# A change to a kernel

A Trainium2 kernel in raw Bass. Each change is traced through the code before it is run; then its result is given, and at the end why.

## The inputs

From the reference program:

~~~python
D_MODEL = 1024
BATCH = 1
SEQ = 512
DEPTH = 2
N_A_LAYERS = DEPTH // 2
N_B_LAYERS = DEPTH - N_A_LAYERS
N_HEADS = 8
A_HEAD_DIM = 64
A_QK_WIDTH = N_HEADS * 2 * A_HEAD_DIM
A_V_WIDTH = N_HEADS * 2 * A_HEAD_DIM
B_GROUPS = ((128, 1), (512, 4), (2048, 16))
B_NUM_GROUPS = len(B_GROUPS)
B_HEAD_DIM = 64
B_QK_WIDTH = B_NUM_GROUPS * N_HEADS * B_HEAD_DIM
B_OUT_WIDTH = N_HEADS * B_HEAD_DIM
Q_BLOCK = 128
REL_BUCKETS = 32
REL_MAX_EXACT = 16
REL_MAX_DIST = 2048
MOE_GROUPS = 4
MOE_EXPERTS_PER_GROUP = 8
MOE_EXPERTS = MOE_GROUPS * MOE_EXPERTS_PER_GROUP
MOE_TOP_K = 2
MOE_HIDDEN = 512
MOE_BLOCK = 128
EPS = 1e-6
kernel_name = 'hybrid_yoco_diffattn_dilated_hmoe'
_drawn_inputs = setup_inputs
def setup_inputs(seed: int = 0) -> dict:
    key = jax.random.key(seed)
    ks = jax.random.split(key, 28)
    D = D_MODEL
    def nrm(k, shape, scale):
        return jax.random.normal(k, shape, jnp.float32) * scale
    def gain(k, shape):
        return 1.0 + 0.02 * jax.random.normal(k, shape, jnp.float32)
    return {
        'x': nrm(ks[0], (BATCH, SEQ, D), 1.0),
        'c': nrm(ks[1], (BATCH, D), 1.0),
        'rel_bias': nrm(ks[2], (REL_BUCKETS, N_HEADS), 0.5),
        'ada_w': nrm(ks[3], (DEPTH, D, 6 * D), 0.02),
        'ada_b': nrm(ks[4], (DEPTH, 6 * D), 0.02),
        'norm_attn': gain(ks[5], (DEPTH, D)),
        'norm_ffn': gain(ks[6], (DEPTH, D)),
        'a_w_qkv': nrm(ks[7], (N_A_LAYERS, D, 2 * A_QK_WIDTH + A_V_WIDTH), D ** -0.5),
        'a_q_norm': gain(ks[8], (N_A_LAYERS, A_HEAD_DIM)),
        'a_k_norm': gain(ks[9], (N_A_LAYERS, A_HEAD_DIM)),
        'a_lambda': nrm(ks[10], (N_A_LAYERS, 4, A_HEAD_DIM), 0.1),
        'a_subln': gain(ks[11], (N_A_LAYERS, 2 * A_HEAD_DIM)),
        'a_w_o': nrm(ks[12], (N_A_LAYERS, A_V_WIDTH, D), A_V_WIDTH ** -0.5),
        'kv_norm': gain(ks[13], (D,)),
        'kv_ada_w': nrm(ks[14], (D, 2 * D), 0.02),
        'kv_ada_b': nrm(ks[15], (2 * D,), 0.02),
        'kv_w': nrm(ks[16], (D, 2 * B_QK_WIDTH), D ** -0.5),
        'kv_k_norm': gain(ks[17], (B_NUM_GROUPS, B_HEAD_DIM)),
        'b_w_q': nrm(ks[18], (N_B_LAYERS, D, B_QK_WIDTH), D ** -0.5),
        'b_q_norm': gain(ks[19], (N_B_LAYERS, B_NUM_GROUPS, B_HEAD_DIM)),
        'b_w_o': nrm(ks[20], (N_B_LAYERS, B_OUT_WIDTH, D), B_OUT_WIDTH ** -0.5),
        'moe_w_group': nrm(ks[21], (DEPTH, D, MOE_GROUPS), D ** -0.5),
        'moe_b_group': nrm(ks[22], (DEPTH, MOE_GROUPS), 0.01),
        'moe_w_expert': nrm(ks[23], (DEPTH, D, MOE_EXPERTS), D ** -0.5),
        'moe_b_expert': nrm(ks[24], (DEPTH, MOE_EXPERTS), 0.01),
        'moe_w_gate': nrm(ks[25], (DEPTH, MOE_EXPERTS, D, MOE_HIDDEN), D ** -0.5),
        'moe_w_up': nrm(ks[26], (DEPTH, MOE_EXPERTS, D, MOE_HIDDEN), D ** -0.5),
        'moe_w_down': nrm(ks[27], (DEPTH, MOE_EXPERTS, MOE_HIDDEN, D), MOE_HIDDEN ** -0.5),
    }
def setup_inputs(seed=0):
    import zlib
    import numpy as np
    out = dict(_drawn_inputs(seed))
    spreads = {}
    factors = {'norm_attn': 7.802,
     'a_q_norm': 8.0,
     'a_k_norm': 6.35,
     'a_subln': 3.907,
     'kv_norm': 8.0,
     'kv_ada_b': 6.49,
     'kv_k_norm': 8.0,
     'b_q_norm': 8.0,
     'moe_b_group': 3.868,
     'moe_b_expert': 5.536}
    for name, (base, spread) in spreads.items():
        noise = np.random.default_rng([zlib.crc32(name.encode()), seed]).standard_normal(out[name].shape)
        drawn = base * np.exp(spread * noise) if base else spread * noise
        out[name] = jnp.asarray(drawn.astype(out[name].dtype))
    for name, factor in factors.items():
        out[name] = (out[name] * factor).astype(out[name].dtype)
    return out
~~~

## The kernel

This version passes the check below. Parts that the changes do not touch are left out, as marked.

~~~python
import math
from contextlib import ExitStack
import numpy as np
import concourse.bass as bass
from concourse import mybir
F32 = mybir.dt.float32
I32 = mybir.dt.int32
ALU = mybir.AluOpType
ACT = mybir.ActivationFunctionType
AX = mybir.AxisListType
ds = bass.ds
P = 128
D = 1024
S = 512
LAYERS = 2
KC = D // P
TC = S // P
H = 8
DH = 64
GROUPS = 3
# ... lines 21 to 28 left out
HALF = 512
# ... lines 30 to 34 left out
C_KEY, C_THR, C_NUM, C_MEAN, C_EPS, C_32 = 556, 588, 610, 642, 770, 771
C_KCOL, C_NCOL, C_SEL, C_END = 772, 773, 774, 810
M_BAND, M_SAME, M_FLIP, M_END = 0, 128, 256, 384
V_C, V_NA, V_KN, V_KAB = 0, 8, 24, 32
V_QG, V_KG, V_SUB, V_BQ, V_BK = 48, 49, 50, 51, 54
# ... lines 40 to 105 left out
ORDER, SLOT = block_order()
LAST_IN_5 = max(i for i in range(MOE_BLOCKS) if i % HOMES[0] == 5)
AT = {b: n for n, b in enumerate(ORDER)}
# ... lines 109 to 149 left out
        self.eng, self.sem, self.base, self.n, self.it, self.per = eng, sem, 0, 0, 0, 0
# ... lines 151 to 161 left out
        self.sem, self.base = sem, base
    def __call__(self, value):
        return self.sem, value + self.base
def program(nc, t, const, masks, buckets, out):
    with ExitStack() as ctx:
# ... lines 167 to 175 left out
        HT = sb("HT", [P, KC * S])
# ... lines 177 to 179 left out
        C = sb("C", [P, C_END])
# ... lines 181 to 190 left out
        small = sb("small", [P, 48])
# ... lines 192 to 200 left out
        psum = ctx.enter_context(nc.psum_tensor("psum", [P, 8 * 512], F32))
        bank = [psum[:, 512 * i:512 * (i + 1)] for i in range(8)]
# ... lines 203 to 208 left out
        ht3 = HT[:, :].rearrange("p (k s) -> p k s", k=KC)
# ... lines 210 to 226 left out
        counts = dict(
            ss_ready=TC, rms_arg=TC, rms_root=TC, xn_ready=TC, xt_pe=KC, ht_ready=KC,
            proj_pe=UNITS0, proj_free=UNITS0, sq_ready=16, ms_pe=16, q_root=16, qk_pe=0, qk_t=0,
            s_pe=STEPS0, logits=STEPS0, exps=STEPS0, probs=STEPS0, pt_pe=STEPS0, pt=STEPS0,
            o_pe=STEPS0, o_out=STEPS0, sub_arg=4, sub_root=4, sub_ready=4, ot_pe=H, ot_ready=H,
            wo_pe=2 * TC, y_added=2 * TC, x_re_in=16, diag=2, gate_pe=2, gate_row=4,
# ... lines 233 to 266 left out
        stat_pe, w_arg, w_exp, share, share_pe, o_t = (sem("stat_pe"), sem("w_arg"), sem("w_exp"), sem("share"),
                                                       sem("share_pe"), sem("o_t"))
# ... lines 269 to 277 left out
        sm = [dict(**{n: Signal(sems[n], l * k) for n, k in counts.items()},
# ... lines 279 to 287 left out
        def out_unit(l, u):
            return divmod(u, TC) if l == 0 else divmod(u, 2)[::-1]
# ... lines 290 to 296 left out
        def slot3(n, k=KC):
            return slot(n).rearrange("p (k m) -> p k m", k=k)
        def arrived(eng, n):
            eng.wait_ge(w_in[SLOT[n]], ARRIVED[n])
# ... lines 301 to 317 left out
        def _(sp):
            def used(n):
# ... lines 320 to 325 left out
                elif kind == "wo":
                    sp.wait_ge(*s["wo_pe"](TC * (i + 1) if l == 0 else 2 * TC))
                elif kind == "v" and l == 0:
                    sp.wait_ge(*s["proj_pe"](UNIT_AT["v", i, 3] + 1))
                elif kind == "v":
                    sp.wait_ge(*s["proj_pe"](TC * (i + 1)))
                elif kind == "kq" and l == 0:
                    sp.wait_ge(*s["proj_pe"](UNIT_AT["q", 2 * i + 1] + 1))
                elif kind == "kq":
                    sp.wait_ge(*s["qk_pe"](6 * (2 * (i // GROUPS) + 1) + 2 * (i % GROUPS) + 2))
# ... lines 336 to 340 left out
            def load(n, src, k=KC):
                slot_free(n)
                sp.dma_start(slot3(n, k), src).then_inc(w_in[SLOT[n]], 16)
# ... lines 344 to 347 left out
            def rows_back(l):
                for b in range(2):
                    sp.wait_ge(*sm[l]["scat"][b](turns["scat"][b]))
                sp.wait_ge(*sm[l]["xr_pe"](2 * NB))
                for c in range(TC):
                    if c == 2:
                        sp.wait_ge(*sm[l]["gu_pe"](2 * NB))
                    elif c == 3:
                        sp.wait_ge(*sm[l]["row_add"](1))
                    sp.dma_start(back_at(c).rearrange("p (k n) -> p k n", k=2), rows_of(l, c)).then_inc(rows_in[c], 16)
            for l in range(LAYERS):
# ... lines 359 to 382 left out
                for i, (p, kind, half) in enumerate(MOE_ORDER):
# ... lines 384 to 386 left out
                    elif kind == "g":
                        if not ranked:
                            sp.wait_ge(*sm[l]["eid_ready"](1))
# ... lines 390 to 392 left out
                    if l == 1 and i == 2:
                        sp.wait_ge(*sm[1]["qk_pe"](N_TILES))
                    elif l == 1 and i == 3:
                        sp.wait_ge(*sm[1]["s_pe"](N_STEPS))
                    elif l == 1 and i == 4:
                        sp.wait_ge(*sm[1]["pt_pe"](N_STEPS))
                    if i == 5:
                        sp.wait_ge(*sm[l]["gath"][0](16))
                    if SLOT[m + i] == RING and PREVIOUS[m + i] is None or l == 1 and i == 5:
                        if l == 0:
                            sp.wait_ge(t1_copy, 3)
                        sp.wait_ge(*sm[l]["xn_out"](16))
                        sp.wait_ge(*sm[l]["route_pe"](2))
                    elif l == 1 and i == 6:
                        sp.wait_ge(*sm[1]["y_added"](2 * TC))
                        sp.wait_ge(*sm[1]["gate_pe"](2))
# ... lines 409 to 415 left out
                with sp.If(most > 0):
                    sp.wait_ge(*sm[l]["dn_pe"](2 * NB))
                    for b in range(OV_ROUNDS):
                        with sp.Fori(0, E) as e:
# ... lines 420 to 422 left out
                            sp.dma_start(slot3(0, 4), g).then_inc(ov[l]["w"].sem, 16)
                            sp.dma_start(slot3(1, 4), u).then_inc(ov[l]["w"].sem, 16)
                            sp.dma_start(slot3(2, 4), d).then_inc(ov[l]["w"].sem, 16)
# ... lines 426 to 432 left out
            for c in range(TC):
                sp.wait_ge(*sm[1]["x_new"](c + 1))
# ... lines 435 to 437 left out
        def _(pool):
# ... lines 439 to 449 left out
            pool.dma_start(fb_d, W[0:H, 0:FALL]).then_inc(fb_out, 16)
            pool.wait_ge(fb_out, 16)
            arrived(pool, AT["kq", 0, 0])
            hankel = bass.AP(fb_d.tensor, 0, [[1, P], [FALL, H], [1, S]])
            pool.dma_start(V[:, 0:H * S].rearrange("p (h s) -> p h s", h=H), hankel).then_inc(hank_in, 16)
            for l in range(LAYERS):
                s, o = sm[l], ov[l]
# ... lines 457 to 471 left out
                for j in range(2):
                    pool.dma_start(rw3[:, j::2, 0:NG], t["moe_w_group"][l].rearrange("(a p j) n -> j p a n", p=P, j=2)[j]).then_inc(s["rw_in"].sem, 16)
                for j in range(2):
                    pool.dma_start(rw3[:, j::2, NG:NR], t["moe_w_expert"][l].rearrange("(a p j) n -> j p a n", p=P, j=2)[j]).then_inc(s["rw_in"].sem, 16)
# ... lines 476 to 481 stand in the diff
                pool.wait_ge(*s["g_zero"](1))
                clear_rows(s["ys_clear"].sem)
                pool.wait_ge(*s["xn2"](TC))
                pool.dma_start(xn_d[l].rearrange("(c p) n -> p c n", p=P), xn3).then_inc(s["xn_out"].sem, 16)
                pool.wait_ge(*s["xn_out"](16))
                if l == 0:
                    pool.wait_ge(*s["xt2_pe"](KC))
                    pool.dma_start(XN[:, 0:3 * P], masks).then_inc(t1_in, 16)
                    hankel4 = bass.AP(fb_d.tensor, FDIST, [[1, P], [FALL, H], [1, P]])
                    pool.dma_start(XN[:, 1024:1024 + H * P].rearrange("p (h s) -> p h s", h=H), hankel4).then_inc(t1_in, 16)
# ... lines 492 to 497 left out
                def scatter(rows, b, signal):
                    pool.indirect_dma_start(ys_d[l], bass.IndirectOffsetOnAxis(ap=rows, axis=0),
                                            HT[:, b * D:(b + 1) * D], None,
# ... lines 501 to 517 left out
                    main_step, step = step, Steps(pool, o["step"].sem)
# ... lines 519 to 541 left out
        def _(act):
            act.dma_start(C[:, :], const).then_inc(const_in, 16)
# ... lines 544 to 553 left out
            for at, src in ((V_BQ, t["b_q_norm"][0]), (V_BK, t["kv_k_norm"])):
                for i in range(2):
                    act.dma_start(W[at:at + GROUPS, i * DH:(i + 1) * DH], src).then_inc(vec_in, 16)
# ... lines 557 to 560 left out
            act.dma_start(V[0:BUCKETS, 4096 + FALL:4096 + FALL + H], t["rel_bias"]).then_inc(bias_in, 16)
# ... lines 562 to 564 left out
            act.activation(lamw[:, 2:4], lamw[:, 0:2], ACT.Exp).then_inc(setup_act, 1)
            for l in range(LAYERS):
                s, o = sm[l], ov[l]
                mod, scl = mods[l], scls[:, l]
                def root(arg, done, c):
                    act.wait_ge(*arg(c + 1))
                    act.activation(small[:, 8 + c:9 + c], small[:, 4 + c:5 + c], ACT.Sqrt).then_inc(done.sem, 1)
# ... lines 572 to 577 stand in the diff
                    elif l == 1:
                        act.wait_ge(*sm[0]["x_new"](c + 1))
                    if c:
                        act.wait_ge(*s["ss_ready"](c))
                    junk = HT[:, 0:D] if l == 0 else W[:, 2048:2048 + D]
                    act.activation(junk, x3[:, c, :], ACT.Square, accum_out=small[:, c:c + 1]).then_inc(s["ss_ready"].sem, 1)
                    if c:
                        root(s["rms_arg"], s["rms_root"], c - 1)
                root(s["rms_arg"], s["rms_root"], TC - 1)
                if l == 1:
                    act.wait_ge(*expert_used(sm[0], LAST_IN_5))
                    for i in range(2):
                        load_half(i)
                if l == 0:
# ... lines 592 to 597 left out
                    for k in range(0, KC, 2):
                        act.wait_ge(*s["xt_pe"](k + 1))
                        act.activation(ht3[:, k, :], bank[2 + k % 4], ACT.Identity,
                                       bias=mod[:, k:k + 1], scale=scl[:, 0, k:k + 1]).then_inc(s["ht_ready"].sem, 2)
                    def tile_square(n):
                        x = TILE_OF[n]
                        act.wait_ge(*s["proj_pe"](n + 1))
# ... lines 605 to 607 left out
                    def tile_root(n):
# ... lines 609 to 613 left out
                        act.activation(RS0, RS0, ACT.Exp, scale=-0.5).then_inc(s["q_root"].sem, 1)
# ... lines 615 to 635 left out
                    def sub_root(p):
                        act.wait_ge(*s["sub_arg"](p + 1))
                        step(act.activation(small[:, 32:40], small[:, 24:32], ACT.Ln))
                        act.activation(small[:, 32:40], small[:, 32:40], ACT.Exp, scale=-0.5).then_inc(s["sub_root"].sem, 1)
                    def head_out(h):
                        act.wait_ge(*s["ot_pe"](h + 1))
                        act.activation(OT0[h], bank[(2, 2, 2, 2, 2, 2, 5, 7)[h]], ACT.Identity,
                                       scale=colV[:, V_SUB:V_SUB + 1]).then_inc(s["ot_ready"].sem, 1)
                    step = Steps(act, act_s)
                    act.add_instruction(mybir.InstLoadActFuncSet(name=nc.get_next_instruction_name(), act_func_set_id=LN_EXP_SET))
                    for n in range(UNITS0 + 6):
# ... lines 647 to 672 left out
                        if n == 28:
                            act.wait_ge(*s["gate_pe"](1))
                            for i in range(2):
                                act.activation(ga_row[0][:, HALF * i:HALF * (i + 1)], bank[3 + i], ACT.Identity).then_inc(
                                    s["gate_row"].sem, 1)
                    for h in (6, 7):
                        head_out(h)
                else:
                    act.add_instruction(mybir.InstLoadActFuncSet(name=nc.get_next_instruction_name(), act_func_set_id=LN_EXP_SET))
                    for k in range(KC):
                        act.wait_ge(*s["xt_pe"](k + 1))
                        act.activation(ht3[:, k, :], bank[4 + k % 4], ACT.Identity, bias=kvm[:, k:k + 1],
                                       scale=scl[:, 2, k:k + 1]).then_inc(s["ht_ready"].sem, 1)
                    for k in range(KC):
                        act.wait_ge(*s["ht_ready"](k + 1))
# ... lines 688 to 697 left out
                    def tile_root(n):
# ... lines 699 to 702 left out
                        act.activation(RS, RS, ACT.Exp, scale=-0.5).then_inc(s["q_root"].sem, 1)
                    def step_exps(x):
                        hp, i = divmod(x, 4)
# ... lines 706 to 720 left out
                    def step_out(x):
                        hp, i = divmod(x, 4)
                        act.wait_ge(*s["o_pe"](x + 1))
                        to = OU[:, i // 2, hp, :]
# ... lines 725 to 738 left out
                                step_exps(x + at)
                    step_exps(15)
                    step_out(13)
                    step_probs(14)
# ... lines 743 to 748 stand in the diff
                    for i in range(2):
                        act.activation(ga_row[1][:, HALF * i:HALF * (i + 1)], bank[6 + i], ACT.Identity).then_inc(
                            s["gate_row"].sem, 1)
                def square(c):
                    act.wait_ge(*s["y_added"](TC + c + 1 if l == 0 else 2 * c + 2))
                    if c:
                        act.wait_ge(*s["ss2"](c))
                    act.activation(W[:, 1024:1024 + D], x3[:, c, :], ACT.Square,
                                   accum_out=small[:, c:c + 1]).then_inc(s["ss2"].sem, 1)
                def early(ks):
                    for k in ks:
                        act.wait_ge(*s["xt2_pe"](k // 2 + 1))
                        act.activation(HT2[l][:, k, 0:256], bank[4 + k // 2][:, 256 * (k % 2):256 * (k % 2 + 1)], ACT.Identity,
                                       bias=mod[:, 24 + k:25 + k], scale=scl[:, 1, k:k + 1]).then_inc(s["ht2"].sem, 1)
# ... lines 763 to 773 left out
                for k in (0, 1, 4, 5):
                    act.wait_ge(*s["xt2_pe"](KC // 2 + k // 2 + 1))
                    act.activation(HT2[l][:, k, 256:512], bank[2 + k // 2][:, 256 * (k % 2):256 * (k % 2 + 1)], ACT.Identity,
                                   bias=mod[:, 24 + k:25 + k], scale=scl[:, 1, k:k + 1]).then_inc(s["ht2"].sem, 1)
# ... lines 778 to 780 left out
                act.activation(small2[:, 20:36], small2[:, 20:36], ACT.Exp).then_inc(s["route_e_done"].sem, 1)
                act.wait_ge(*s["route_e"](2))
                act.activation(small2[:, 36:40], small2[:, 36:40], ACT.Exp).then_inc(s["route_e_done"].sem, 1)
                act.wait_ge(*s["gate_pe"](2))
                for i in range(2):
                    act.activation(gf_row[:, HALF * i:HALF * (i + 1)], bank[5 + i], ACT.Identity).then_inc(s["gate_row"].sem, 1)
# ... lines 787 to 818 left out
                with act.If(most > 0):
                    for bb in range(OV_ROUNDS):
                        with act.Fori(0, E) as e:
# ... lines 822 to 831 left out
                            act.activation(V[:, 4 * D:4 * D + HALF], bank[2][:, :], ACT.Silu).then_inc(o["silu"].sem, 1)
        @block.vector
        def _(dve):
# ... lines 835 to 855 left out
            dve.memset(V[BUCKETS:BUCKETS + 1, 4096 + FALL:4096 + FALL + H], NEG).then_inc(setup_dve, 1)
            dve.wait_ge(setup_pe, 3)
            step(dve.tensor_copy(W[0:H, 0:512], bank[2][0:H, :]))
            dve.tensor_copy(W[0:H, 512:512 + 3 * P], bank[3][0:H, 0:3 * P]).then_inc(setup_dve, 1)
            for l in range(LAYERS):
                s, o = sm[l], ov[l]
                mod, scl = mods[l], scls[:, l]
                def mean_square(sq, arg, c):
                    dve.wait_ge(*sq(c + 1))
                    dve.tensor_scalar(small[:, 4 + c:5 + c], small[:, c:c + 1], 1.0 / D, EPS, ALU.mult, ALU.add).then_inc(arg.sem, 1)
                def normalised(root, ready, c, pairs=False):
                    dve.wait_ge(*root(c + 1))
                    step(dve.reciprocal(small[:, 12 + c:13 + c], small[:, 8 + c:9 + c]))
                    to, x = xn3[:, c, :], x3[:, c, :]
                    if pairs:
                        to, x = to.rearrange("p (a j q) -> p a j q", j=2, q=P), x.rearrange("p (a q j) -> p a j q", j=2, q=P)
                    dve.tensor_scalar(to, x, small[:, 12 + c:13 + c], None, ALU.mult).then_inc(ready.sem, 1)
# ... lines 873 to 907 left out
                if l == 0:
# ... lines 909 to 914 left out
                    for k in range(1, KC, 2):
                        dve.wait_ge(*s["xt_pe"](k + 1))
                        dve.tensor_scalar(ht3[:, k, :], bank[2 + k % 4], scl[:, 0, k:k + 1], mod[:, k:k + 1], ALU.mult, ALU.add).then_inc(q_ht, 1)
                    def unit_out(n):
                        if UNIT[n][0] == "v":
                            _, g, c = UNIT[n]
                            dve.wait_ge(*s["proj_pe"](n + 1))
                            if n == UNIT_AT["v", 0, 0]:
                                dve.wait_ge(setup_pe, 11)
                            dve.tensor_copy(val[0][:, c, HALF * g:HALF * (g + 1)], bank[n % 2]).then_inc(s["proj_free"].sem, 1)
# ... lines 925 to 1003 left out
                else:
                    for k in range(KC):
                        dve.wait_ge(*s["ht_ready"](k + 1))
                        dve.tensor_scalar(HTQ[:, k, :], bank[4 + k % 4], scl[:, 0, k:k + 1], mod[:, k:k + 1], ALU.mult, ALU.add).then_inc(q_ht, 1)
                    for u in range(GROUPS * TC):
                        g, c = divmod(u, TC)
                        dve.wait_ge(*s["proj_pe"](u + 1))
                        dve.tensor_copy(val[1][:, c, g * HALF:(g + 1) * HALF], bank[u % 4]).then_inc(s["proj_free"].sem, 1)
# ... lines 1012 to 1020 left out
                    dve.wait_ge(half_col, GROUPS * TC)
# ... lines 1022 to 1038 left out
                    def step_top(x):
                        hp, i = divmod(x, 4)
# ... lines 1041 to 1061 left out
                    picks = W[0:H, 2560:3072]
                    step(dve.tensor_copy(picks.rearrange("p (h n) -> p h n", h=H),
                                         ident[0:H, 0:H].unsqueeze(2).broadcast_to([H, H, DH])))
                    e0, e1, za, zb = (HT[0:H, 2048 + S * i:2048 + S * (i + 1)].rearrange("p (n r) -> p n r", r=4)
                                      for i in range(4))
                    nm0, sm0 = (bank[i][0:H].rearrange("p (n r) -> p n r", r=4) for i in (0, 2))
                    nm1, sm1 = (by_residue(bank[i][0:H]) for i in (1, 3))
                    dve.wait_ge(stat_pe, 1)
                    step(dve.tensor_copy(za, nm0))
                    step(dve.tensor_tensor(za, za, nm1, ALU.min))
                    dve.tensor_tensor(e0, za, nm0, ALU.subtract)
                    dve.tensor_tensor(e1, za, nm1, ALU.subtract).then_inc(w_arg, 1)
                    step_probs(14)
                    dve.wait_ge(stat_pe, 2)
# ... lines 1076 to 1084 stand in the diff
                        dve.wait_ge(share_pe, hp + 1)
                        dve.wait_ge(*s["o_out"](2 * hp + 2))
                        b0 = (4, 0)[hp % 2]
                        dve.tensor_tensor(ht3[:, hp, :], OU[:, 0, hp, :], bank[b0], ALU.mult)
                        step(dve.tensor_tensor(OU[:, 1, hp, :], OU[:, 1, hp, :], bank[b0 + 1], ALU.mult))
                        dve.tensor_tensor(ht3[:, hp, :], ht3[:, hp, :], OU[:, 1, hp, :], ALU.add).then_inc(o_t, 1)
                if l == 0:
                    dve.wait_ge(*s["x_re_in"](16))
                dve.wait_ge(*s["gate_row"](2))
                norms_at = ({5: (0, 1), 6: (2,), 7: (3,)}, {2: (0,), 4: (1,), 6: (2,), 7: (3,)})[l]
                for u in range(2 * TC):
                    hf, c = out_unit(l, u)
                    cols = slice(hf * HALF, (hf + 1) * HALF)
                    dve.wait_ge(*s["wo_pe"](u + 1))
                    step(dve.tensor_tensor(W[:, 0:HALF], bank[WO_BANKS[l][u]], ga_row[l][:, cols], ALU.mult))
                    dve.tensor_tensor(x3[:, c, cols], x3[:, c, cols], W[:, 0:HALF], ALU.add).then_inc(s["y_added"].sem, 1)
                    dve.wait_ge(*s["y_added"](u + 1))
                    for ch in norms_at.get(u, ()):
                        mean_square(s["ss2"], s["arg2"], ch)
                        normalised(s["root2"], s["xn2"], ch, pairs=True)
# ... lines 1105 to 1190 left out
                dve.tensor_scalar(below, num, rank_col, C[0:E, C_NCOL:C_NCOL + 1], ALU.is_equal, ALU.mult).then_inc(s["picked"].sem, 1)
# ... lines 1192 to 1255 left out
                def hidden_t(e, b):
# ... lines 1257 to 1259 left out
                    dve.tensor_copy(V[:, 5 * D + b * HALF:5 * D + (b + 1) * HALF], bank[1][:, :]).then_inc(s["hid_t"].sem, 1)
                def y_out(p, b, hfs=range(2)):
                    if p == 0:
                        dve.wait_ge(*s["gate_row"](4))
                    if p >= 2:
                        dve.wait_ge(*s["scat"][b](16 * (p // 2)))
                    for hf in hfs:
                        dve.wait_ge(*s["dn_pe"](p * 2 + hf + 1))
                        to = slice(b * D + hf * HALF, b * D + (hf + 1) * HALF)
                        dve.scalar_tensor_tensor(HT[:, to], bank[6 + hf], slot_gate[:, COLS[p]:COLS[p] + 1],
                                                 gf_row[:, hf * HALF:(hf + 1) * HALF], ALU.mult, ALU.mult).then_inc(s["y_evac"].sem, 1)
# ... lines 1271 to 1292 left out
                with dve.If(most > 0):
# ... lines 1294 to 1315 left out
                    for bb in range(OV_ROUNDS):
                        with dve.Fori(0, E) as e:
# ... lines 1318 to 1320 left out
                            at = V[:, 4 * D:4 * D + HALF]
                            dve.tensor_tensor(at, at, bank[4][:, :], ALU.mult).then_inc(o["hid"].sem, 1)
                            dve.wait_ge(*o["hid_pe"](e + (u0 + 1)))
                            dve.tensor_copy(V[:, 5 * D:5 * D + HALF], bank[1][:, :]).then_inc(o["hid_t"].sem, 1)
                            dve.wait_ge(*o["dn_pe"](e + (u0 + 1)))
                            for hf in range(2):
                                dve.scalar_tensor_tensor(HT[:, hf * HALF:(hf + 1) * HALF], bank[6 + hf], gatec[:, 0:1],
                                                         gf_row[:, hf * HALF:(hf + 1) * HALF], ALU.mult, ALU.mult).then_inc(o["y"].sem, 1)
# ... lines 1329 to 1334 left out
                    step = main_step
                for c in range(TC):
                    dve.wait_ge(*s["add_pe"](TC + c + 1))
                    for hf in range(2):
                        cols = slice(hf * HALF, (hf + 1) * HALF)
# ... lines 1340 to 1354 stand in the diff
            pe.wait_ge(const_in, 16)
            pe.wait_ge(vec_in, 16 * N_VEC)
            pe.transpose(bank[0][:, 0:V_END], W[0:V_END, 0:P], ident[0:V_END, 0:V_END]).then_inc(setup_pe, 1)
            pe.transpose(bank[1][:, 0:96], W[0:96, P:2 * P], ident[0:96, 0:96]).then_inc(setup_pe, 1)
            pe.wait_ge(setup_dve, 5)
            rel = V[0:BUCKETS + 1, 4096 + FALL:4096 + FALL + H]
            pe.matmul(bank[2][0:H, :], rel, V[0:BUCKETS + 1, 4096:4096 + 512], start=True, stop=True)
            pe.matmul(bank[3][0:H, 0:3 * P], rel, V[0:BUCKETS + 1, 4608:4608 + 3 * P], start=True, stop=True).then_inc(setup_pe, 1)
            def mod_reduce(i):
# ... lines 1364 to 1369 left out
                for j in range(4):
                    by_two = slice(2 * P * (j // 2) + j % 2, 2 * P * (j // 2 + 1), 2)
                    ins = pe.matmul(bank[6][:, 4 * i + j:4 * i + j + 1], acc[:, by_two if 6 <= i < 10 else slice(j * P, (j + 1) * P)],
                                    C[:, C_32:C_32 + 1] if i < 4 else ones[:, 0:1], start=True, stop=True)
                ins.then_inc(mod_red, 1)
            for i in range(4):
                n = AT["mod", 0, i]
                arrived(pe, n)
                if i >= 2:
                    pe.wait_ge(mod_part, i - 1)
                for r in range(2):
                    for q in range(4):
                        k = 4 * r + q
                        ins = pe.matmul(bank[4 + i % 2][32 * q:32 * (q + 1), :], W[:, 2048 + 32 * k:2048 + 32 * (k + 1)],
                                        slot3(n)[:, k, :], start=(r == 0), stop=(r == 1))
                ins.then_inc(mod_pe, 1)
                if i:
                    mod_reduce(i - 1)
            mod_reduce(3)
# ... lines 1389 to 1395 stand in the diff
                            at = 256 * (k % 2) + c * P
                            ins = pe.transpose(bank[4 + k // 2][:, at:at + P], xn3[:, c, k * P:(k + 1) * P], ident)
                        if k % 2:
                            ins.then_inc(s["xt2_pe"].sem, 1)
                if l == 0:
                    def turned_in(k):
                        if k % 2:
                            pe.wait_ge(q_ht, k // 2 + 1)
                        else:
                            pe.wait_ge(*s["ht_ready"](k + 1))
                    pe.wait_ge(*s["xn_ready"](TC))
# ... lines 1407 to 1414 left out
                    def unit(n):
                        if n >= 2:
                            pe.wait_ge(*s["proj_free"](n - 1))
                        if UNIT[n][0] == "v":
                            _, g, c = UNIT[n]
                            x = AT["v", 0, g]
# ... lines 1421 to 1437 left out
                        ins.then_inc(s["proj_pe"].sem, 1)
                    def tile_ms(n):
# ... lines 1440 to 1444 left out
                        pe.matmul(bank[2], C[:, C_MEAN:C_MEAN + P], SQ0, start=True, stop=True).then_inc(s["ms_pe"].sem, 1)
# ... lines 1446 to 1481 left out
                    def out_part(u, ks):
                        hf, c = divmod(u, TC)
                        w3 = slot3(AT["wo", 0, hf])
                        for k in ks:
                            ins = pe.matmul(bank[WO_BANKS[0][u]], OT0[k][:, c * P:(c + 1) * P], w3[:, k, :],
                                            start=(k == 0), stop=(k == KC - 1))
                        if ks[-1] == KC - 1:
                            ins.then_inc(s["wo_pe"].sem, 1)
                    for n in range(UNITS0 + 6):
# ... lines 1491 to 1536 left out
                            ins.then_inc(s["gate_pe"].sem, 1)
                        elif n == 29:
                            for u in range(3):
                                out_part(u, range(5, 6))
                            arrived(pe, AT["wo", 0, 1])
                            for u in (4, 5):
                                pe.wait_ge(*s["gate_row"](u - 3))
                                out_part(u, range(0, 6))
# ... lines 1545 to 1548 left out
                    pe.wait_ge(*s["ot_ready"](H))
                    for u in range(6):
                        out_part(u, range(6, 8))
                    for u in (6, 7):
                        pe.wait_ge(*s["y_added"](u - 5))
                        out_part(u, range(0, 8))
# ... lines 1555 to 1560 stand in the diff
                            pe.wait_ge(*s["ht_ready"](k - 3))
                            pe.wait_ge(q_ht, k - 3 + KC // 2)
# ... lines 1563 to 1568 stand in the diff
                        if u >= 1:
                            pe.wait_ge(half_col, u)
                        for i in HALVES_AT[u]:
                            at = 4 * N_MOD0 + 2 * i
                            pe.wait_ge(half_sum, i + 1)
                            for j in range(2):
# ... lines 1575 to 1581 stand in the diff
                            arrived(pe, n)
# ... lines 1583 to 1590 stand in the diff
                            ins = pe.matmul(bank[u % 4], rows, slot3(n)[:, k, :], start=(k == 0), stop=(k == KC - 1))
                        ins.then_inc(s["proj_pe"].sem, 1)
                        if u >= 2:
                            half_reduce(u - 2)
                    for u in (10, 11):
                        half_reduce(u)
                    def tile_ms(n):
# ... lines 1598 to 1602 left out
                        pe.matmul(bank[2], C[:, C_MEAN:C_MEAN + P], SQ[n % 2], start=True, stop=True).then_inc(s["ms_pe"].sem, 1)
                    def tile(n):
                        hp, g, kind = n // 6, (n % 6) // 2, n % 2
                        x = AT["kq", 1, GROUPS * (hp // 2) + g]
                        if hp % 2 == 0 and kind == 0:
                            arrived(pe, x)
# ... lines 1609 to 1621 left out
                    def step_scores(x):
                        hp, i = divmod(x, 4)
                        pe.wait_ge(*s["qk_t"](6 * hp + (2 if i < 2 else 6)))
# ... lines 1625 to 1650 left out
                    def step_values(x):
                        hp, i = divmod(x, 4)
                        for hd in range(2):
                            pe.wait_ge(*turned[hd](x + 1))
                        if i % 2 == 0:
                            pe.wait_ge(*s["o_out"](2 * hp + i // 2))
# ... lines 1657 to 1700 left out
                        ins = pe.matmul(bank[6 + i], ones, ga_diag[1][:, 4 * i:4 * i + 4, :], start=True, stop=True)
                    ins.then_inc(s["gate_pe"].sem, 1)
                    for _ in range(3):
                        pe.matmul(bank[5], ones, C[:, 0:512], start=True, stop=True)
# ... lines 1705 to 1730 stand in the diff
                pe.wait_ge(*s["ht2"](KC))
                pe.wait_ge(*s["xn2"](3))
                def late_turns(c):
                    for k in range(KC):
# ... lines 1735 to 1747 left out
                pe.wait_ge(*s["y_added"](7))
# ... lines 1749 to 1766 left out
                ins.then_inc(s["gate_pe"].sem, 1)
# ... lines 1768 to 1882 left out
                with pe.If(most > 0):
# ... lines 1884 to 1894 left out
                    for bb in range(OV_ROUNDS):
                        with pe.Fori(0, E) as e:
# ... lines 1897 to 1906 left out
                            for i in range(2):
                                for k in range(KC):
                                    ins = pe.matmul(bank[2 + 2 * i][:, :], V[:, 2 * D + k * P:2 * D + (k + 1) * P],
                                                    slot3(i)[:, k, :], start=(k == 0), stop=(k == KC - 1))
# ... lines 1911 to 1917 left out
                            for hf in range(2):
                                for k in range(4):
                                    ins = pe.matmul(bank[6 + hf][:, :], V[:, 5 * D + k * P:5 * D + (k + 1) * P],
                                                    slot3(2, 4)[:, k, hf * HALF:(hf + 1) * HALF],
# ... lines 1922 to 1927 left out
                for hf in range(2):
                    pe.wait_ge(*s["y_evac"](2 * NB - 1 + hf))
                    for c in range(TC):
                        at = D * ((NB - 1) % 2) + hf * HALF
# ... lines 1932 to 1938 stand in the diff
        'moe_w_gate', 'moe_w_up', 'moe_w_down']
def kernel(**inputs):
    import concourse.bacc as _bacc
    from concourse.bass_utils import run_bass_kernel_spmd as _run
# ... lines 1943 to 1955 left out
~~~

## The check

Each version is built for the chip and then run in the instruction-level simulator with its race detector on. The run must end, and the outputs must be finite and agree with the reference within bounds. A version can fail by a data race, a semaphore race, a deadlock, NaN or inf, wrong values, a read of memory that it has not written, or a refusal by the build. The simulator fills memory that was never written with NaN and refuses most reads of bytes that still belong to an earlier tile.

## Change 1, to the kernel above

~~~diff
--- before.py
+++ after.py
@@ -476,6 +476,8 @@
                 pool.dma_start(rbias[:, 0:NG], t["moe_b_group"][l:l + 1, :].broadcast_to([P, NG])).then_inc(s["rw_in"].sem, 16)
                 pool.dma_start(rbias[:, NG:NR], t["moe_b_expert"][l:l + 1, :].broadcast_to([P, E])).then_inc(s["rw_in"].sem, 16)
                 pool.wait_ge(*s["gate_pe"](1))
+                if l == 1:
+                    pool.wait_ge(o_t, 4)
                 gate_diag(ga_diag[l], mods[l][:, 40:48])
                 pool.wait_ge(*s["y_added"](1))
                 pool.memset(V[:, 0:2 * D], 0.0).then_inc(s["g_zero"].sem, 1)
@@ -572,6 +574,8 @@
                 def load_half(i):
                     at = 256 * (i + 2 * (N_MOD0 - 16))
                     act.dma_start(half_slot(i), t["ada_w"][1][:, at:at + 256].rearrange("(k p) n -> p k n", p=P)).then_inc(half_in[i % 2], 16)
+                if l == 1:
+                    act.activation(small[:, 44:45], C[:, C_32:C_32 + 1], ACT.Sqrt)
                 for c in range(TC):
                     if l == 0 and c == 0:
                         act.wait_ge(x_in, 16)
@@ -743,6 +747,10 @@
                     act.wait_ge(w_arg, 1)
                     act.activation(HT[0:H, 2048:3072], HT[0:H, 2048:3072], ACT.Exp).then_inc(w_exp, 1)
                     step_probs(15)
+                    act.wait_ge(w_arg, 2)
+                    act.activation(HT[0:H, 3072:3584], HT[0:H, 3072:3584], ACT.Ln).then_inc(w_exp, 1)
+                    act.wait_ge(w_exp, 2)
+                    act.activation(HT[0:H, 3072:3584], HT[0:H, 3072:3584], ACT.Exp, scale=-1.0).then_inc(w_exp, 1)
                     step_out(15)
                 if l == 1:
                     act.wait_ge(*s["gate_pe"](1))
@@ -1076,9 +1084,9 @@
                     dve.wait_ge(w_exp, 1)
                     dve.tensor_tensor(za, e0, sm0, ALU.mult)
                     step(dve.tensor_tensor(zb, e1, sm1, ALU.mult))
+                    dve.tensor_tensor(za, za, zb, ALU.add).then_inc(w_arg, 1)
                     step_probs(15)
-                    step(dve.tensor_tensor(za, za, zb, ALU.add))
-                    step(dve.reciprocal(za, za))
+                    dve.wait_ge(w_exp, 3)
                     dve.tensor_tensor(e0, e0, za, ALU.mult)
                     dve.tensor_tensor(e1, e1, za, ALU.mult).then_inc(share, 1)
                     for hp in range(4):
@@ -1340,15 +1348,13 @@
                         ins = dve.tensor_tensor(x3[:, c, cols], x3[:, c, cols], bank[LAST_BANKS[hf][c]], ALU.add)
                     ins.then_inc(s["x_new"].sem, 1)
                     dve.wait_ge(*s["x_new"](c + 1))
-                    if l == 0:
-                        n1 = sm[1]
-                        if c >= 1:
-                            mean_square(n1["ss_ready"], n1["rms_arg"], c - 1)
+                    if l == 0 and c >= 2:
+                        mean_square(sm[1]["ss_ready"], sm[1]["rms_arg"], c - 2)
+                if l == 0:
+                    n1 = sm[1]
+                    for c in range(TC):
                         if c >= 2:
-                            normalised(n1["rms_root"], n1["xn_ready"], c - 2)
-                if l == 0:
-                    mean_square(n1["ss_ready"], n1["rms_arg"], TC - 1)
-                    for c in range(TC - 2, TC):
+                            mean_square(n1["ss_ready"], n1["rms_arg"], c)
                         normalised(n1["rms_root"], n1["xn_ready"], c)
         @block.tensor
         def _(pe):
@@ -1389,7 +1395,7 @@
             for l in range(LAYERS):
                 s, o = sm[l], ov[l]
                 def early_turns():
-                    pe.wait_ge(*s["y_added"](6))
+                    pe.wait_ge(*s["y_added"](6 if l == 0 else 5))
                     pe.wait_ge(*s["xn2"](2))
                     for k in range(KC):
                         for c in range(2):
@@ -1555,6 +1561,13 @@
                         if u == 6:
                             early_turns()
                 else:
+                    def first_value(k):
+                        if k == 0:
+                            arrived(pe, AT["v", 1, 0])
+                        pe.wait_ge(*s["ht_ready"](k + 1))
+                        ins = pe.matmul(bank[0], ht3[:, k, 0:P], slot3(AT["v", 1, 0])[:, k, :], start=(k == 0), stop=(k == KC - 1))
+                        if k == KC - 1:
+                            ins.then_inc(s["proj_pe"].sem, 1)
                     pe.wait_ge(*s["xn_ready"](TC))
                     for k in range(KC):
                         if k >= 4:
@@ -1563,6 +1576,10 @@
                         for c in range(TC):
                             ins = pe.transpose(bank[4 + k % 4][:, c * P:(c + 1) * P], xn3[:, c, k * P:(k + 1) * P], ident)
                         ins.then_inc(s["xt_pe"].sem, 1)
+                        if k >= 2:
+                            first_value(k - 2)
+                    for k in (KC - 2, KC - 1):
+                        first_value(k)
                     def half_reduce(u):
                         if u == 0:
                             pe.wait_ge(q_ht, KC + KC // 2)
@@ -1575,7 +1592,7 @@
                                 ins = pe.matmul(bank[6][:, at + j:at + j + 1], HALF_ACC[i % 4][:, slice(j, 2 * P, 2) if 4 <= i < 12 else slice(j * P, (j + 1) * P)],
                                                 ones[:, 0:1], start=True, stop=True)
                         ins.then_inc(half_red, 1)
-                    for u in range(GROUPS * TC):
+                    for u in range(1, GROUPS * TC):
                         g, c = divmod(u, TC)
                         n = AT["v", 1, g]
                         if c == 0:
@@ -1583,8 +1600,6 @@
                         if u >= 4:
                             pe.wait_ge(*s["proj_free"](u - 3))
                         for k in range(KC):
-                            if u == 0:
-                                pe.wait_ge(*s["ht_ready"](k + 1))
                             if u == TC:
                                 pe.wait_ge(htp, k + 1)
                             rows = (HTP if g else ht3)[:, k, c * P:(c + 1) * P]
@@ -1705,26 +1720,37 @@
                     pe.wait_ge(share, 1)
                     for hd in range(2):
                         pe.wait_ge(*turned[hd](N_STEPS))
-                    for hp in range(4):
-                        if hp >= 2:
-                            pe.wait_ge(o_t, hp - 1)
+                    w3 = slot3(AT["wo", 1, 0], 4)
+                    def weight_rows(hp):
                         for i in range(2):
                             ins = pe.matmul(bank[(4, 0)[hp % 2] + i], W[0:H, 2560 + hp * P:2560 + (hp + 1) * P],
                                             HT[0:H, 2048 + S * i:2048 + S * (i + 1)], start=True, stop=True)
                         ins.then_inc(share_pe, 1)
-                    pe.wait_ge(o_t, 4)
+                    def out_part(u, ks):
+                        hf, c = out_unit(1, u)
+                        for k in ks:
+                            ins = pe.matmul(bank[WO_BANKS[1][u]], ht3[:, k, c * P:(c + 1) * P], w3[:, k, hf * HALF:(hf + 1) * HALF],
+                                            start=(k == 0), stop=(k == 3))
+                        if ks[-1] == 3:
+                            ins.then_inc(s["wo_pe"].sem, 1)
+                    weight_rows(0)
+                    weight_rows(1)
+                    pe.wait_ge(o_t, 1)
+                    weight_rows(2)
                     arrived(pe, AT["wo", 1, 0])
-                    w3 = slot3(AT["wo", 1, 0], 4)
-                    for u in range(2 * TC):
-                        hf, c = out_unit(1, u)
+                    for k in range(4):
+                        pe.wait_ge(o_t, k + 1)
+                        for u in range(4):
+                            out_part(u, range(k, k + 1))
+                        if k == 0:
+                            pe.wait_ge(o_t, 2)
+                            weight_rows(3)
+                    for u in range(4, 2 * TC):
                         if u == 6:
                             early_turns()
-                        if u >= 4:
-                            pe.wait_ge(*s["y_added"]((1, 2, 5, 6)[u - 4]))
-                        for k in range(4):
-                            ins = pe.matmul(bank[WO_BANKS[1][u]], ht3[:, k, c * P:(c + 1) * P], w3[:, k, hf * HALF:(hf + 1) * HALF],
-                                            start=(k == 0), stop=(k == 3))
-                        ins.then_inc(s["wo_pe"].sem, 1)
+                        if u >= 6:
+                            pe.wait_ge(*s["y_added"](u - 1))
+                        out_part(u, range(4))
                 def stay_warm(n):
                     for _ in range(n):
                         pe.matmul(bank[7], ones, C[:, 0:512], start=True, stop=True)
@@ -1932,7 +1958,7 @@
                         pe.matmul(bank[LAST_BANKS[hf][c]], LAST_OH[:, c * P:(c + 1) * P], HT[:, at:at + HALF],
                                   start=True, stop=True).then_inc(s["add_pe"].sem, 1)
 N_VEC = 5 + 4 + 4 + 3
-WO_BANKS = ((0, 1, 6, 2, 3, 4, 0, 1), (0, 1, 2, 3, 0, 1, 0, 1))
+WO_BANKS = ((0, 1, 6, 2, 3, 4, 0, 1), (2, 3, 6, 7, 0, 1, 0, 1))
 _INS = ['x', 'c', 'rel_bias', 'ada_w', 'ada_b', 'norm_attn', 'norm_ffn', 'a_w_qkv', 'a_q_norm', 'a_k_norm',
         'a_lambda', 'a_subln', 'a_w_o', 'kv_norm', 'kv_ada_w', 'kv_ada_b', 'kv_w', 'kv_k_norm',
         'b_w_q', 'b_q_norm', 'b_w_o', 'moe_w_group', 'moe_b_group', 'moe_w_expert', 'moe_b_expert',
~~~

### Trace

1. The hunks, in order.
 - Pool: for l == 1, adds `pool.wait_ge(o_t, 4)` before `gate_diag`.
 - ACT: a Sqrt of one column into `small[:, 44:45]` at the start of l == 1.
 - ACT: Ln, then Exp with scale -1, on `HT[0:H, 3072:3584]`; `w_arg` is awaited at 2 and `w_exp` now reaches 3.
 - DVE: the add raises `w_arg`, the reciprocal goes, and `w_exp` 3 is awaited.
 - DVE: the end of layer 0 reorders `mean_square` and `normalised`.
 - PE: `early_turns` waits for `y_added` 5 in layer 1.
 - PE: `first_value` interleaves value unit 0 (bank 0) with the turns; the unit loop starts at 1.
 - PE: share rows and output projection are interleaved over banks 0, 1, 4, 5 and the new `WO_BANKS[1]`.
 - `WO_BANKS[1]` becomes (2, 3, 6, 7, 0, 1, 0, 1).

2. Pool's new wait. `o_t` gets one increment for each of hp = 0..3, so 4 is reachable. Does `o_t` need Pool's layer-1 diagonal? The printed DVE loop waits for `share_pe` and `o_out` only, and the second `gate_pe` comes after the projection. No cycle appears.

3. The Sqrt reads `C`, loaded at the start of the kernel, and `C_32` = 771 is below `C_END` = 810. Column 44 lies inside the 48 of `small`. The printed users are columns 0 to 39; any other use is in lines left out. `LN_EXP_SET` is loaded again before layer 1's Ln and Exp work.

4. Ln/Exp in place of the reciprocal. `za` is i = 2 of `HT[0:H, 2048 + S * i:...]`, that is 3072:3584, the slice ACT uses. DVE writes `za = e0*sm0`, then `zb` with a step, then the add, which brings `w_arg` to 2. ACT awaits 2, Ln makes `w_exp` 2, ACT awaits 2, and Exp makes it 3. DVE awaits 3. The self-wait between the two ACT instructions is present.
 Could the two engines block each other? ACT runs `step_probs(15)` before awaiting `w_arg` 2, and DVE raises `w_arg` before its own `step_probs(15)`. DVE needs `w_exp` 1, which ACT raises before `step_probs(15)`. No cycle. The values: the side with the smaller of `nm0` and `nm1` gets weight exp(0) = 1, times a softmax sum relative to its maximum, so Ln gets a positive finite number.

5. End of layer 0. DVE at c = 2 does `mean_square(0)` awaiting `ss_ready` 1; at c = 3 `mean_square(1)` awaiting 2. ACT: square 0, square 1, root 0 (needs arg 1), square 2 (x_new 3), root 1 (needs arg 2), square 3, root 2, root 3. After the loop DVE does normalised 0 and 1; `mean_square(2)` needs `ss_ready` 3, given by square 2; normalised 2 needs root 2, whose arg 3 was just raised; then `mean_square(3)` and normalised 3. All four close.

6. `first_value`. The turns for k = 0, 1, 2 go to banks 4, 5, 6; then `first_value(0)` awaits `ht_ready` 1, fed by `xt_pe` 1. At k = 7 it runs `first_value(5)`, awaiting `ht_ready` 6, fed by `xt_pe` 6. The last two follow the loop. Accumulation in bank 0 starts at k = 0 and stops at k = 7, and turns use banks 4 to 7 only, so no flag clears it. Bank 0's earlier DVE readers precede `xn_ready` 4. `arrived` for `v, 1, 0` is called in it, which the loop from u = 1 now skips. `proj_pe` becomes 1 once, then 2 to 12. `half_reduce(u - 2)` still begins at u = 2. This closes.

7. Share rows. hp 0 uses banks 4/5, hp 1 banks 0/1; hp 2 returns to 4/5 after `o_t` 1; hp 3 returns to 0/1 after `o_t` 2. Each wait covers DVE's last read of its pair. Output part k reads `ht3[:, k]`, columns up to 2047, after `o_t` k + 1, while the share rows read columns 2048:3072. No overlap.

8. New projection banks. Units 0 and 1 write banks 2 and 3, last read by DVE as `sm0` and `sm1`, before `share`: ordered by `share` 1. Units 4 and 5 write banks 0 and 1 after `o_t` 4: ordered. Units 6 and 7 await `y_added` 5 and 6, the readers of units 4 and 5: ordered. Units 2 and 3 write banks 6 and 7. Who else reads these?
 PE has just issued `ins = pe.matmul(bank[6 + i], ones, ga_diag[1]...)` with the `gate_pe` increment. ACT reads them: after `step_out(15)` it runs `act.wait_ge(*s["gate_pe"](1))` and `act.activation(ga_row[1]..., bank[6 + i], ...)`, each raising `gate_row`.

9. Does anything make PE await that read before `out_part(2, range(0, 1))`? The PE lines from the gate matmul on are continuous: three warm matmuls into bank 5, `share` 1, `turned[hd](N_STEPS)`, `weight_rows(0)`, `weight_rows(1)`, `o_t` 1, `weight_rows(2)`, `arrived` of the weights, `o_t` 1 again, then units 0 to 3 with k = 0.
 - `share` comes from DVE after `w_exp` 3. ACT raises that before `step_out(15)`, hence before the gate reads.
 - `turned` at 16 concerns the turned probabilities that `step_values(15)` consumes, and `step_out(15)` awaits that product. It cannot stand for an ACT read after `step_out(15)`.
 - `o_t` 1 needs `share_pe` 1, which PE raises itself, and `o_out` 2, an early ACT output. Even `o_t` 4 needs only `o_out` 8, the output of `step_out(15)` at the latest, still before the gate reads.
 - `gate_row` 2 is awaited by DVE only after its hp loop, so only `y_added` carries it to PE, and unit 2 awaits no `y_added`.
 So PE's write of bank 6, with `start=True`, and ACT's read of it are unordered; bank 7 likewise with unit 3.

10. Was this so before? The old row (0, 1, 2, 3, 0, 1, 0, 1) never touched banks 6 and 7, and `early_turns` reached them after `y_added`, which follows `gate_row` 2. In layer 0, where gate rows sit in banks 3 and 4, PE explicitly awaits `gate_row` (u - 3) for units 4 and 5. Layer 1 has no counterpart. The Trainium skill, "PSUM — Partial Sum Buffer", says a TensorE write and a ScalarE read in one bank and quadrant at once is a collision which the hardware does not arbitrate.

11. The remaining place: `early_turns` at u = 6 awaits `y_added` 5 and `xn2` 2. DVE raises `xn2` 2 after unit 4, which needs only `wo_pe` 5. Banks 4 and 5 were last read before `o_t` 3, banks 6 and 7 by units 2 and 3. No deadlock and no new overlap.

12. Forecast: the waits all complete, and the arithmetic change is sound. The one fault is that PE's units 2 and 3 of layer 1 overwrite banks 6 and 7 with no ordering after ACT's copy of the attention gate row. Timing might often put the copy first, but the missing edge exists on every schedule, and the race detector should report it before wrong values could be compared.

Verdict before the run: it fails with a data race (chance of passing: 7 in 100).

### Result

The version failed with a data race.

~~~text
PsumBankConflict: PSUM bank conflict (core 0): PE WRITE(psum) and the earlier Activation READ(psum) both use PSUM bank 6, partitions 0-31, and nothing orders them: the earlier instruction is Activation instruction #668 and engine PE is only synchronized with Activation instructions through #667.
Prior Instruction I-3695 : ACT Activation wait:S[gate_pe]>=3 out=[dt.float32@T_set+1024:[[4096, 128], [1, 512]]] in=[dt.float32@psum_set+3072:[[4096, 128], [1, 512]], 0, 1, 0] func=ActivationFunctionType.Identity  update:S[gate_row]++1
Current Instruction I-10565 :  PE Matmult out=[dt.float32@psum_set+3072:[[4096, 128], [1, 512]]] in=[dt.float32@ring_set:[[24576, 128], [1, 512]], dt.float32@HT_set+128:[[4096, 128], [1, 128]]] start_tensor_calc=True stop_tensor_calc=False tile_size=(128, 128) tile_position=(0, 0) 
~~~

## Trying a fix

Step 9 found this. PE's write at `psum_set+3072` is bank 6; `HT_set+128` makes it unit 2, k = 0. Activation #668 is the unordered first gate copy; PE knows only #667. Both first writes need `gate_row`: unit 2 count 1, unit 3 count 2.

~~~diff
--- before.py
+++ after.py
@@ -1742,4 +1742,6 @@
                         pe.wait_ge(o_t, k + 1)
                         for u in range(4):
+                            if k == 0 and u >= 2:
+                                pe.wait_ge(*s["gate_row"](u - 1))
                             out_part(u, range(k, k + 1))
                         if k == 0:
~~~

Unit 2 now follows ACT's copy of bank 6 and unit 3 that of bank 7. ACT reaches both copies without `o_t` or any projection result, so no cycle forms, and `gate_row` 3 and 4 come only after the second `gate_pe`. The later parts of units 2 and 3 follow in queue order. The remaining risk is a second fault hidden by this one, such as another user of `small[:, 44:45]` in left-out lines. Chance of passing: 88 in 100.

The patched version passed the check.

The run, in the simulator and not on a chip, confirms that the two counts order PE's first writes of banks 6 and 7 after ACT's copies. The patch cures the fault and keeps every hunk of the change. It holds unit 2 and what PE issues behind it until bank 6 is copied, and unit 3 and what follows until bank 7 is copied; the copy of bank 7 may still overlap unit 2's first matmul. No other printed place needs the wait. The other hunks passed together, so none is proven alone, and the forecast's worry about `small[:, 44:45]` did not show.

## Why change 1 failed

The deciding rule is in the message and in the Trainium skill's PSUM page: a TensorE write and a ScalarE read of one bank and quadrant must be ordered. Before the change the old bank row kept the projection off the gate row's banks, and `early_turns` reached them behind `y_added`. The chip does not arbitrate, so an overlap there gives an error and likely wrong gate values; the overlap itself is not run.

The trace in hindsight. The forecast of a data race was right. Steps 8 and 9 decided it, and they hold: the new banks against ACT's gate copy, with PE's waits on `share`, `turned` and `o_t` followed back to their sources. Step 3 leaves other uses of column 44 to left-out lines, and step 6 speaks only of DVE readers of bank 0. The patched version passes with all the hunks kept, so the check finds no fault in the logarithm form of the reciprocal, the interleaved `first_value` and the new `early_turns` count taken together.

To carry over. When a change moves matmul outputs to other PSUM banks or issues them earlier, list the last read or write by every other engine of each new bank, in the quadrants that the matmul writes, and find the wait by which PE learns that this access is done. A wait on work that the other engine did just before it does not cover it.
